# A change to a kernel

A Trainium2 kernel in raw Bass. Each change is traced through the code before it is run; then its result is given, and at the end why.

## The inputs

From the reference program:

~~~python
D_MODEL = 1024
BATCH = 1
SEQ = 256
DEPTH = 2
DEC_BATCH = 8
DEC_SEQ = 8
PAST_LEN = 2048
PAGE_SIZE = 128
D_MIX = 2 * D_MODEL
HG_WIDTH = D_MIX // 2
HG_KDIM = 128
HG_HEADS = HG_WIDTH // HG_KDIM
HG_VDIM = HG_WIDTH // HG_HEADS
HG_CHUNK = 32
LB_FLOOR = 1e-30
M_DINNER = D_MIX - HG_WIDTH
M_HEADDIM = 64
M_HEADS = M_DINNER // M_HEADDIM
M_DSTATE = 128
M_GROUPS = 2
CONV_W = 4
CONV_DIM = M_DINNER + 2 * M_GROUPS * M_DSTATE
M_CHUNK = 64
DT_MIN = 0.001
DT_MAX = 0.1
D_FF = 2816
EPS = 1e-6
PROJ_SIZES = (HG_HEADS * HG_KDIM, HG_HEADS * HG_KDIM, HG_HEADS * HG_VDIM, HG_HEADS * HG_VDIM, M_DINNER, CONV_DIM, M_HEADS)
D_PROJ = sum(PROJ_SIZES)
PROJ_SPLITS = tuple(int(s) for s in np.cumsum(PROJ_SIZES)[:-1])
kernel_name = "hymba_hgrn2_mamba2_macaron_step"
_drawn_inputs = setup_inputs
def setup_inputs(seed: int = 0) -> dict:
    key = jax.random.key(seed)
    ks = jax.random.split(key, 24)
    f32 = jnp.float32
    def nrm(k, shape, fan):
        return jax.random.normal(k, shape, f32) * (fan ** -0.5)
    def gauss(k, shape, s=1.0):
        return jax.random.normal(k, shape, f32) * s
    dt = jnp.exp(jax.random.uniform(ks[9], (DEPTH, M_HEADS), f32) * (math.log(DT_MAX) - math.log(DT_MIN)) + math.log(DT_MIN))
    return {
        "x_prompt": gauss(ks[0], (BATCH, SEQ, D_MODEL)),
        "x_sample": gauss(ks[1], (DEC_BATCH, DEC_SEQ, D_MODEL)),
        "state_hgrn": gauss(ks[2], (DEPTH, DEC_BATCH, HG_HEADS, HG_KDIM, HG_VDIM), 0.5),
        "state_ssm": gauss(ks[3], (DEPTH, DEC_BATCH, M_HEADS, M_HEADDIM, M_DSTATE), 0.5),
        "state_conv": gauss(ks[4], (DEPTH, DEC_BATCH, CONV_W - 1, CONV_DIM)),
        "w_in": nrm(ks[5], (DEPTH, D_MODEL, D_PROJ), D_MODEL),
        "hg_lb_logits": gauss(ks[6], (DEPTH, HG_HEADS * HG_KDIM)),
        "conv_w": nrm(ks[7], (DEPTH, CONV_W, CONV_DIM), CONV_W),
        "conv_b": gauss(ks[8], (DEPTH, CONV_DIM), 0.02),
        "dt_bias": dt + jnp.log(-jnp.expm1(-dt)),
        "a_log": jnp.log(jax.random.uniform(ks[10], (DEPTH, M_HEADS), f32, minval=1.0, maxval=16.0)),
        "d_skip": 1.0 + gauss(ks[11], (DEPTH, M_HEADS), 0.1),
        "hg_norm_w": 1.0 + gauss(ks[12], (DEPTH, HG_WIDTH), 0.05),
        "ssm_norm_w": 1.0 + gauss(ks[13], (DEPTH, M_DINNER), 0.05),
        "w_out": nrm(ks[14], (DEPTH, D_MIX, D_MODEL), D_MIX),
        "ffn1_w_gate": nrm(ks[15], (DEPTH, D_MODEL, D_FF), D_MODEL),
        "ffn1_w_up": nrm(ks[16], (DEPTH, D_MODEL, D_FF), D_MODEL),
        "ffn1_w_down": nrm(ks[17], (DEPTH, D_FF, D_MODEL), D_FF),
        "ffn2_w_gate": nrm(ks[18], (DEPTH, D_MODEL, D_FF), D_MODEL),
        "ffn2_w_up": nrm(ks[19], (DEPTH, D_MODEL, D_FF), D_MODEL),
        "ffn2_w_down": nrm(ks[20], (DEPTH, D_FF, D_MODEL), D_FF),
        "norm_gain": 1.0 + gauss(ks[21], (DEPTH, 6, D_MODEL), 0.05),
    }
def setup_inputs(seed=0):
    import zlib
    import numpy as np
    out = dict(_drawn_inputs(seed))
    spreads = {}
    factors = {}
    for name, (base, spread) in spreads.items():
        noise = np.random.default_rng([zlib.crc32(name.encode()), seed]).standard_normal(out[name].shape)
        drawn = base * np.exp(spread * noise) if base else spread * noise
        out[name] = __import__('jax').numpy.asarray(drawn.astype(out[name].dtype))
    for name, factor in factors.items():
        out[name] = (out[name] * factor).astype(out[name].dtype)
    return out
~~~

## The kernel

This version passes the check below. Parts that the changes do not touch are left out, as marked.

~~~python
from contextlib import ExitStack
import concourse.bass as bass
from concourse import mybir
F32 = mybir.dt.float32
F32R = mybir.dt.float32r
I32 = mybir.dt.int32
U8 = mybir.dt.uint8
ACT = mybir.ActivationFunctionType
ALU = mybir.AluOpType
ds = bass.ds
P = 128
LAYERS = 2
D = 1024
DT_ = D // P
SEQ = 256
NB, SL = 8, 8
NS = NB * SL
T = SEQ + NS
FF = 2816
FT = FF // P
KD = 128
HH_ = 8
HG = 4
MH, HD = 16, 64
PAIRS = MH // 2
CT = 12
CW = 4
PADP = CW - 1 + SEQ
PADS = CW - 1 + SL
XBW = PADP + NB * PADS
CVW = XBW - (CW - 1)
# ... lines 32 to 36 left out
UNIT = 2048
U_UP1 = 0
U_DOWN1 = U_UP1 + FT
U_IN = U_DOWN1 + FT // 2
U_OUT = U_IN + 26
U_UP2 = U_OUT + 8
U_DOWN2 = U_UP2 + FT
UNITS = U_DOWN2 + FT // 2
# ... lines 45 to 51 stand in the diff
NROW_A = 84
PROWC_AT = 128
TILES = ((0, 128), (128, 128), (256, 64))
TURNS = (0, 2, 1)
# ... lines 56 to 60 left out
    def __init__(self, ctx, nc, name, per_layer, before=0):
        self.sem = ctx.enter_context(nc.semaphore(name))
        self.per_layer, self.before = per_layer, before
    def after(self, l, n):
        return l * self.per_layer + (n + self.before)
# ... lines 66 to 68 left out
def build(nc, a, o, ctx):
    base = (nc.sbuf_base + 31) // 32 * 32
    top = nc.sbuf_usable_end
    def place(name, shape, dtype, at):
        size = 4 if dtype in (F32, F32R, I32) else 1
        n = size
        for s in shape[1:]:
            n *= s
        assert at + n <= top, (name, at + n, top)
        return nc.alloc_sbuf_tensor_at(name, shape, dtype, offset=at), (at + n + 31) // 32 * 32
    at = base
    X, at = place("X", [P, DT_, T], F32, at)
    at_xh = at
    XH, at = place("XH", [P, DT_, T], F32R, at)
    at_xl = at
    XL, at = place("XL", [P, DT_, T], F32R, at)
    at_hh = at
    HH, at = place("HH", [P, FT, T], F32R, at)
    at_hl = at
    HL, at = place("HL", [P, FT, T], F32R, at)
    RAW, at = place("RAW", [P, 2, UNIT], F32, at)
    WH, at = place("WH", [P, 2, UNIT], F32R, at)
    WL, at = place("WL", [P, 2, UNIT], F32R, at)
    IDENT, at = place("IDENT", [P, P], F32, at)
    ONES, at = place("ONES", [P, P], F32, at)
    TRI, at = place("TRI", [P, P], F32, at)
    USTR, at = place("USTR", [P, P], F32, at)
    TRI8, at = place("TRI8", [NS, NS], F32, at)
    USTR8, at = place("USTR8", [NS, NS], F32, at)
    TRI8P, at = place("TRI8P", [NS, P], F32, at)
    MASK, at = place("MASK", [P, 8, P], U8, at)
    BLK4, at = place("BLK4", [NS, NB // 2], F32, at)
    SEL, at = place("SEL", [P, HG, P], F32, at)
    PALL, at = place("PALL", [P, LAYERS, C_END], F32, at)
    PAR, at = place("PAR", [P, C_END], F32, at)
    EPST, at = place("EPST", [P, 1], F32, at)
    FREE, at = place("FREE", [P, 1], F32, at)
    FREEV, at = place("FREEV", [P, 1], F32, at)
    ROOT, at = place("ROOT", [P, T], F32, at)
    RINV, at = place("RINV", [P, T], F32, at)
    WDT, at = place("WDT", [P, DT_, MH], F32, at)
    DTT, at = place("DTT", [P, 3, MH], F32, at)
    DTW, at = place("DTW", [P, 5, 3, MH], F32, at)
    AT, at = place("AT", [P, 3, MH], F32, at)
    REM, at = place("REM", [P, 4, MH], F32, at)
    CUMS, at = place("CUMS", [P, 3, MH], F32, at)
# ... lines 115 to 135 left out
    YROW, _ = place("YROW", [P, 3, D], F32, at_sg)
# ... lines 137 to 140 left out
    PRE1, _ = place("PRE1", [P, HG, T], F32, at_hh + 8 * T * 4)
    KF1, _ = place("KF1", [P, HG, T], F32, at_hh + 12 * T * 4)
    QF1, _ = place("QF1", [P, HG, T], F32, at_hl + 8 * T * 4)
    VF1, _ = place("VF1", [P, HG, T], F32, at_hl + 12 * T * 4)
    GO1, _ = place("GO1", [P, HG, T], F32, at_hl + 4 * T * 4)
    SUF, e = place("SUF", [P, HG, T], F32, e)
    at_w = e
    W, e = place("W", [P, 2, HG, T], F32, e)
    SQO, _ = place("SQO", [P, HG, T], F32, at_w)
    RTO, _ = place("RTO", [P, T], F32, at_w + HG * T * 4)
# ... lines 151 to 159 stand in the diff
    tail = 16 * T * 4
    SIN0, e0 = place("SIN0", [P, NB, KD], F32, at_hh + tail)
    SIN1, e1 = place("SIN1", [P, NB, KD], F32, at_hl + tail)
    S1, e0 = place("S1", [P, HG, KD], F32, e0)
    S2, e1 = place("S2", [P, HG, KD], F32, e1)
    assert e0 <= at_hl and e1 <= at_hl + FT * T * 4
# ... lines 166 to 172 stand in the diff
    DTX, e = place("DTX", [P, 3, MH * HD], F32, e)
    BTOK, e = place("BTOK", [P, 3, 2 * P], F32, e)
    GM, em = place("GM", [P, 3, 2, P], F32, at_hh + tail + NB * KD * 4)
# ... lines 176 to 182 stand in the diff
    SIN = (SIN0, SIN1, SIN2)
    HSIN2 = [place(f"HSIN2{g}", [P, NB, KD], F32, at_hh + (4, 12)[g] * T * 4)[0] for g in range(2)]
    HSIN = [(SIN0, SIN1, s) for s in HSIN2]
    CO, _ = place("CO", [27, CT * P], F32, at_hh + 8 * T * 4)
    WX, e3 = place("WX", [P, 3, MH * HD], F32, at_xb)
    HT1, e3 = place("HT1", [P, MH * HD], F32, e3)
    assert e3 <= at_xb + CT * XBW * 4
    ST, e4 = place("ST", [P, 2, 2, 2, P], F32, at_xh)
    STS, e4 = place("STS", [NS, 2, 2, NS], F32, e4)
    DEC, e4 = place("DEC", [P, 2, NB], F32, e4)
    ECX, e4 = place("ECX", [P, 2, MH], F32, e4)
    YX, e4 = place("YX", [P, 2, 2, HD], F32, e4)
    SP, e4 = place("SP", [P, 2, P], F32, e4)
    assert e4 <= at_xl
    HTS, e5 = place("HTS", [P, NB, P], F32, at_xl)
    BMK, e5 = place("BMK", [NS, NB // 2, P], F32, e5)
    CUMT, e5 = place("CUMT", [32 + MH, T], F32, e5)
    CM, e5 = place("CM", [P, 2, 2, P], F32, e5)
    assert e5 <= at_hh
    SQS, _ = place("SQS", [P, PAIRS, T], F32, at_xb)
    PS = ctx.enter_context(nc.psum_tensor("PS", [P, 8, 512], F32))
    def gain(l, i, k):
        return PALL[:, l, C_GAIN + 8 * i + k:C_GAIN + 8 * i + k + 1]
    def col(c):
        return PAR[:, c:c + 1]
    def sig(name, per_layer=0, before=0):
        return Signal(ctx, nc, name, per_layer, before)
# ... lines 210 to 252 left out
    vturn_ready = sig("vturn_ready", 2 * 3)
    vtok_ready = sig("vtok_ready", 2 * 3)
    kturn_ready = sig("kturn_ready", 2 * 3)
    ktok_ready = sig("ktok_ready", 2 * 3)
# ... lines 257 to 262 left out
    hs_stored = tuple(sig(f"hs_stored{s}", 2 * 16 * n, 16) for s, n in enumerate(SLOT_HEADS))
    vm_ready = sig("vm_ready", HH_)
    upd_ready = sig("upd_ready", HH_)
# ... lines 266 to 276 left out
    gor_ready = sig("gor_ready", 4)
# ... lines 278 to 291 left out
    xb_ready = sig("xb_ready", 12)
    z_ready = sig("z_ready", 4)
    acc_ready = sig("acc_ready", CT)
    tap_ready = sig("tap_ready", 3 * CT)
    xc_ready = sig("xc_ready", 6)
    cs_ready = sig("cs_ready", 2)
    csturn_ready = sig("csturn_ready", 1)
    co_ready = sig("co_ready", 1)
    co_stored = sig("co_stored", 32)
# ... lines 301 to 319 left out
    ecx_ready = sig("ecx_ready", 1)
# ... lines 321 to 327 left out
    ssm_new = sig("ssm_new", PAIRS)
# ... lines 329 to 334 stand in the diff
    ysn_ready = sig("ysn_ready", PAIRS)
# ... lines 336 to 341 left out
    def unit(u0, i=None, step=2):
        if i is None:
            return u0 % 2, u0, u0 // 2
        return u0 % 2, i * step + u0, i * (step // 2) + u0 // 2
    @block.sync
    def _(sp):
        sp.dma_start(XROW[:, 0:2, :], a["x_prompt"][0].rearrange("(n p) d -> p n d", p=P)).then_inc(x_rows_in.sem, 16)
        sp.dma_start(XROW[0:NS, 2, :], a["x_sample"].rearrange("b t d -> (b t) d")).then_inc(x_rows_in.sem, 16)
        def fetch_columns(l, w, u, c0):
            slot, n, _ = u
# ... lines 352 to 354 left out
        def fetch_rows(l, w, u, r0):
            slot, n, _ = u
# ... lines 357 to 379 left out
        for l in range(LAYERS):
# ... lines 381 to 389 left out
            for s in hs_stored:
                sp.wait_ge(s.sem, s.after(l, s.per_layer))
            ssm_state_in(l, 0)
            ssm_state_in(l, 1)
# ... lines 394 to 400 stand in the diff
                if i + 3 < PAIRS:
# ... lines 402 to 406 left out
        for c in range(4):
            d = slice(2 * P * c, 2 * P * c + 2 * P)
            sp.wait_ge(yout_ready.sem, 2 * c + 2)
            sp.dma_start(o["y_prompt"][0, :, d].rearrange("(n p) d -> p n d", p=P), YROW[:, 0:2, d]).then_inc(y_stored.sem, 16)
            sp.dma_start(o["y_sample"].rearrange("b t d -> (b t) d")[:, d], YROW[0:NS, 2, d]).then_inc(y_stored.sem, 16)
        sp.wait_ge(y_stored.sem, 128)
    @block.gpsimd
    def _(pool):
# ... lines 415 to 429 left out
        def hgrn(l, g):
# ... lines 431 to 439 left out
            for h in range(HG):
# ... lines 441 to 449 left out
                if g == 1 and h == 0:
                    nc.gpsimd.memset(XB[:, :, 0:CW - 1], 0.0).then_inc(zeros_ready.sem, 1)
                pool.wait_ge(qs_ready.sem, qs_ready.after(l, g * 4 + h + 1))
                s = HSIN[g][h % 3]
                nc.gpsimd.tensor_tensor(
                    s[:], s[:],
                    PROJ[g][0][:, h, SEQ + SL - 1:T:SL].rearrange("p (b o) -> p b o", o=1).broadcast_to([P, NB, KD]),
                    ALU.mult).then_inc(decayed.sem, 1)
        def blocked_keys(g):
            nc.gpsimd.tensor_tensor(
# ... lines 460 to 466 stand in the diff
            nc.gpsimd.tensor_copy(
# ... lines 468 to 474 stand in the diff
                nc.gpsimd.tensor_tensor(
                    WX[0:tn, n, :].rearrange("p (h d) -> p h d", d=HD),
                    DTX[0:tn, n, :].rearrange("p (h d) -> p h d", d=HD),
                    REM[0:tn, n, :].rearrange("p (h o) -> p h o", o=1).broadcast_to([tn, MH, HD]),
                    ALU.mult).then_inc(wx_ready.sem, 1)
            nc.gpsimd.tensor_tensor(
                WXB[:].rearrange("p (h d) -> p h d", d=HD), DTX[:, 0, :].rearrange("p (h d) -> p h d", d=HD),
                REM[:, 3, :].rearrange("p (h o) -> p h o", o=1).broadcast_to([P, MH, HD]), ALU.mult).then_inc(wx_ready.sem, 1)
# ... lines 483 to 519 left out
    def _(act):
        def copy(out, in_, scale=1.0):
            return nc.scalar.activation(out, in_, ACT.Copy, scale=scale)
# ... lines 523 to 527 left out
        def ahead(u):
            return u[0], u[1] + 2, u[2] + 1
# ... lines 530 to 640 left out
        def conv_input(l, j):
# ... lines 642 to 646 left out
            copy(XB[:, 2 * j:2 * j + 2, CW - 1:PADP], PS[:, 6:8, 0:SEQ]).then_inc(xb_ready.sem, 1)
            copy(XB[:, 2 * j:2 * j + 2, PADP:].rearrange("p c (b j) -> p c b j", j=PADS)[:, :, :, CW - 1:],
                 PS[:, 6:8, SEQ:T].rearrange("p c (b j) -> p c b j", j=SL)).then_inc(xb_ready.sem, 1)
        def values(l, g):
            for j, n in enumerate(TURNS):
                tn = TILES[n][1]
                act.wait_ge(vturn_ready.sem, vturn_ready.after(l, g * 3 + j + 1))
                copy(VTOK[0:tn, n, :], PS[0:tn, 4 + j % 2, :]).then_inc(vtok_ready.sem, 1)
        def newest_tap(l, q):
            if q == 0:
                act.wait_ge(pads_ready.sem, pads_ready.after(l, 3))
                act.wait_ge(zeros_ready.sem, zeros_ready.after(l, 1))
# ... lines 659 to 677 stand in the diff
                for j, half in HALVES[place]:
                    if half and j <= LAST_UNIT[g]:
                        projected(l, 1, j) if g == 0 else conv_input(l, j) if j < 6 else gate(l, 0)
# ... lines 681 to 687 left out
            if g == 1:
                act.wait_ge(cturn_ready.sem, cturn_ready.after(l, 1))
                for c in range(3):
                    copy(XB[:, c::3, PADP:].rearrange("p q (b j) -> p q b j", j=PADS)[:, :, :, 0:CW - 1],
                         PS[:, 5, c * 96:(c + 1) * 96].rearrange("p (b j q) -> p q b j", b=NB, q=4)).then_inc(pads_ready.sem, 1)
# ... lines 693 to 699 stand in the diff
            copy(S1[:], PS[:, 4, :].rearrange("p (h v) -> p h v", v=KD)).then_inc(s1_ready.sem, 1)
            act.wait_ge(s2_ready.sem, s2_ready.after(l, g + 1))
            act.dma_start(o["hgrn_prompt"][ds(l, 1), 0, ds(g * 4, 4)].rearrange("o h k v -> k (o h) v"),
# ... lines 703 to 708 stand in the diff
                    newest_tap(l, 0)
                act.wait_ge(snew_ready.sem, snew_ready.after(l, g * 4 + h + 1))
                act.dma_start(o["hgrn_sample"][ds(l, 1), :, ds(g * 4 + h, 1)].rearrange("o b h k v -> k (o b h) v"),
                              HSIN[g][h % 3][:]).then_inc(hs_stored[h % 3].sem, 16)
# ... lines 713 to 731 stand in the diff
                        act.wait_ge(dt_step.sem, dt_step.after(l, 4))
                        nc.scalar.activation(DTW[r, 2, n], DTW[r, 1, n], ACT.Exp).then_inc(dt_exp.sem, 1)
                    else:
                        act.wait_ge(dt_exp.sem, dt_exp.after(l, 2))
# ... lines 736 to 749 stand in the diff
            nc.scalar.activation(REM[:, 3], PS[:, 1, 48:64], ACT.Exp).then_inc(rem_ready.sem, 1)
            nc.scalar.activation(ECX[:], PS[:, 1, 80:144].rearrange("p (n c) -> p n c", c=32)[:, :, 0:MH], ACT.Exp).then_inc(ecx_ready.sem, 1)
            for r in (slice(0, MH), slice(32, 32 + MH)):
# ... lines 753 to 758 stand in the diff
                                     ).then_inc(e_ready.sem, 1)
                act.wait_ge(span_ready.sem, span_ready.after(l, 2 * i + 2))
                nc.scalar.activation(STS[:, i % 2].rearrange("p h t -> p (h t)"), STS[:, i % 2].rearrange("p h t -> p (h t)"), ACT.Exp
# ... lines 762 to 764 left out
                for h in range(2):
# ... lines 766 to 783 stand in the diff
                if i:
                    act.wait_ge(yx_raw.sem, yx_raw.after(l, i))
                copy(HTS[:].rearrange("p (c b) n -> p c (b n)", c=2), PS[:, 6:8, :]).then_inc(hts_ready.sem, 1)
# ... lines 787 to 789 left out
                for s in range(2):
                    for h in range(2):
                        c = P * s + HD * h
                        copy(YX[:, s, h], PS[:, 1, c:c + HD], ECX[:, s, 2 * i + h:2 * i + h + 1]).then_inc(yx_ready.sem, 1)
                act.wait_ge(sp_stored[i % 2].sem, sp_stored[i % 2].after(l, i // 2 * 16))
# ... lines 795 to 800 stand in the diff
            split_hi(l, unit(U_OUT + 2))
# ... lines 802 to 809 stand in the diff
                copy(HH[:, 8 + 2 * c:10 + 2 * c, :], Z[:, 2 * c:2 * c + 2]).then_inc(yh_ready.sem, 1)
# ... lines 811 to 844 left out
    def _(dve):
        V = nc.vector
        def split_lo(l, u):
            slot, n, _ = u
            dve.wait_ge(hi_ready.sem, hi_ready.after(l, n) + 1)
            V.tensor_tensor(WL[:, slot, :], RAW[:, slot, :], WH[:, slot, :].bitcast(F32), ALU.subtract).then_inc(lo_ready.sem, 1)
        def ahead(u):
            return u[0], u[1] + 2, u[2] + 1
# ... lines 853 to 891 left out
        t0, tn = TILES[1]
# ... lines 893 to 1023 left out
        def decays(l, g):
            pre, kf = PROJ[g][0:2]
            dve.wait_ge(fsig_ready.sem, fsig_ready.after(l, g * 4 + 4))
            for h in range(HG):
                w = [col(g * 4 + (b + h)) for b in (C_OML, C_LBF)]
                V.tensor_scalar(pre[:, h], pre[:, h], w[0], w[1], ALU.mult, ALU.add).then_inc(fk_ready.sem, 1)
                V.tensor_scalar(kf[:, h], kf[:, h], w[0], None, ALU.mult).then_inc(fk_ready.sem, 1)
        def older_tap(l, q, j):
            for c in range(4):
                k = 4 * q + c
                if j == 0:
# ... lines 1035 to 1041 stand in the diff
            dve.wait_ge(hgz_ready.sem, hgz_ready.after(l, g * 3 + 3))
            dve.wait_ge(fk_ready.sem, fk_ready.after(l, g * 8 + 8))
            dve.wait_ge(q_ready.sem, q_ready.after(l, g * 2 + 2))
            w1, w2 = halves(W[:, 1], 1)
            V.tensor_tensor(w1, halves(kf[:], 1)[0], halves(SUF[:], 1)[0], ALU.mult).then_inc(w_ready.sem, 1)
            V.tensor_tensor(w2, halves(qf[:], 1)[1], halves(pre[:], 1)[1], ALU.mult).then_inc(w_ready.sem, 1)
        def hgrn(l, g):
            PRE, KF, QF, _, GO = PROJ[g]
            def beside(place):
                for j, half in HALVES[place]:
                    if half and j <= LAST_UNIT[g]:
                        split_lo(l, ahead(unit(U_IN + 8 + 8 * g + j)))
            if g:
                first_weighted(l, g)
            for i, m in enumerate(LEVELS, 1):
                w1, w2 = halves(W[:, i % 2], m)
                k1, _ = halves(KF[:], m)
                _, q2 = halves(QF[:], m)
                s1, _ = halves(SUF[:], m)
# ... lines 1061 to 1086 left out
            for h in range(HG):
# ... lines 1088 to 1092 left out
                dve.wait_ge(decayed.sem, decayed.after(l, g * 4 + h + 1))
                dve.wait_ge(upd_ready.sem, upd_ready.after(l, g * 4 + h + 1))
# ... lines 1095 to 1104 stand in the diff
                h = slice(2 * j, 2 * j + 2)
                V.tensor_tensor(GO[:, h], GO[:, h], PS[:, 4:6, 0:T], ALU.mult).then_inc(gor_ready.sem, 1)
            dve.wait_ge(gor_ready.sem, gor_ready.after(l, g * 2 + 2))
            for h in range(HG):
                V.scalar_tensor_tensor(SQO[:, h], PS[:, h, 0:T], col(C_HGN + 4 * g + h), GO[:, h],
                                       ALU.mult, ALU.mult).then_inc(ohg_ready.sem, 1)
            beside(13)
# ... lines 1112 to 1118 stand in the diff
                V.tensor_tensor(DTW[r, 0, n], PS[r, 7, 0:48].rearrange("p (n h) -> p n h", h=MH)[:, n],
                                PAR[r, C_DTB:C_DTB + MH].rearrange("p (o h) -> p o h", o=1).broadcast_to([r.stop, n.stop - n.start, MH]),
                                ALU.add).then_inc(dt_step.sem, 1)
# ... lines 1122 to 1140 left out
        def spans(l, i):
# ... lines 1142 to 1146 left out
            for n, (t0, tn) in enumerate(TILES):
                for h in range(2):
                    q = V.tensor_scalar(ST[:, i % 2, n, h] if n < 2 else STS[:, i % 2, h], PS[0:tn, 4 + h, t0:t0 + tn],
                                        CUMS[0:tn, n, 2 * i + h:2 * i + h + 1], 0.0, ALU.subtract, ALU.min)
# ... lines 1151 to 1162 stand in the diff
                b = 3 if j == 1 else 0
                V.tensor_tensor(DTX[0:tn, n, :].rearrange("p (h d) -> p h d", d=HD),
                                PS[0:tn, b:b + 2, :].rearrange("p b (h d) -> p (b h) d", d=HD),
                                DTT[0:tn, n, :].rearrange("p (h o) -> p h o", o=1).broadcast_to([tn, MH, HD]),
# ... lines 1167 to 1172 left out
            def weigh(i):
# ... lines 1174 to 1179 left out
                V.tensor_tensor(s, s, GM[0:NS, 2, g:g + 1, 0:NS].broadcast_to([NS, 2, NS]), ALU.mult).then_inc(st_ready.sem, 1)
            weigh(0)
            for i in range(PAIRS):
# ... lines 1183 to 1187 left out
                V.tensor_tensor(s, s, PS[:, 2:4, :], ALU.add).then_inc(ssm_new.sem, 1)
# ... lines 1189 to 1191 left out
                V.scalar_tensor_tensor(XC[:, i], XC[:, i], col(C_DSK + i), PS[:, 0, 0:T], ALU.mult, ALU.add).then_inc(ydone.sem, 1)
            dve.wait_ge(z_ready.sem, z_ready.after(l, 4))
# ... lines 1194 to 1203 stand in the diff
            for c in range(4):
# ... lines 1205 to 1211 left out
        for l in range(LAYERS):
            V.tensor_copy(PAR[:].rearrange("p (o c) -> p o c", o=1), PALL[:, ds(l, 1), :]).then_inc(par_ready.sem, 1)
# ... lines 1214 to 1239 left out
    def _(pe):
        pe.wait_ge(consts_done.sem, 1)
        pe.wait_ge(x_rows_in.sem, 32)
        for n, (t0, tn) in enumerate(TILES):
# ... lines 1244 to 1254 left out
        for _ in range(2):
# ... lines 1256 to 1261 left out
        def by_columns(l, u, banks):
            slot, n, _ = u
            pe.wait_ge(lo_ready.sem, lo_ready.after(l, n) + 1)
            for s, b in enumerate(banks):
                for k in range(DT_):
                    q = dense(PS[:, b, 0:T], slot, k * 256 + s * P, XH[:, k], XL[:, k], k == 0, k == DT_ - 1)
            q.then_inc(unit_done.sem, 1)
# ... lines 1269 to 1350 left out
        def turn(src, n, bank, sem):
            t0, tn = TILES[n]
            for h in range(HG):
                q = pe.transpose(PS[0:tn, bank, h * KD:(h + 1) * KD], src[:, h, t0:t0 + tn], IDENT[:])
            q.then_inc(sem.sem, 1)
# ... lines 1356 to 1377 left out
        def hgrn(l, g):
            def beside(place):
                for j, half in HALVES[place]:
                    if j <= LAST_UNIT[g]:
                        u = 8 * g + j
                        if half == 0:
                            s, n = evacuated(l, u)
                            pe.wait_ge(s.sem, s.after(l, n))
                        half_unit(l, unit(U_IN + 8 + u), 6 + half, half)
            pe.wait_ge(v_ready.sem, v_ready.after(l, g * 2 + 2))
            if g == 0:
# ... lines 1389 to 1402 stand in the diff
                if i == 1:
                    pe.wait_ge(vtok_ready.sem, vtok_ready.after(l, g * 3 + 3))
# ... lines 1405 to 1411 left out
            if g == 1:
                for c in range(3):
                    q = pe.transpose(PS[:, 5, c * 96:(c + 1) * 96], CROW[:, c * P:(c + 1) * P], IDENT[0:96, 0:96])
                q.then_inc(cturn_ready.sem, 1)
# ... lines 1416 to 1424 stand in the diff
                pe.wait_ge(ktok_ready.sem, ktok_ready.after(l, g * 3 + 2 * n + 1))
# ... lines 1426 to 1432 left out
            for h in range(HG):
# ... lines 1434 to 1442 left out
                for r in range(2):
                    for j in range(4):
                        p = slice(32 * j, 32 * j + 32)
                        q = pe.matmul(PS[p, h, T:T + P], QM[:, r, h, p], HSIN[g][s][:, 2 * j + r], start=False, stop=(r == 1),
                                      skip_group_check=True)
# ... lines 1448 to 1459 left out
                pe.matmul(PS[:, h, SEQ:T].rearrange("p (j c) -> p j c", c=2 * SL), YT[:, h % 2],
                          IDENT[:].rearrange("p (j c) -> p j c", c=32)[:, :, 0:2 * SL], start=False, stop=True,
                          skip_group_check=True).then_inc(o_ready.sem, 1)
# ... lines 1463 to 1469 left out
            for j in range(2):
                if j:
                    pe.wait_ge(gor_ready.sem, gor_ready.after(l, g * 2 + 1))
# ... lines 1473 to 1487 stand in the diff
                u = USTR if n < 2 else USTR8
# ... lines 1489 to 1498 left out
            def running_sums(i):
# ... lines 1500 to 1502 left out
                for h in range(2):
                    r = slice(32 * h, 32 * h + MH)
# ... lines 1505 to 1513 stand in the diff
            for j, n in enumerate(TURNS):
# ... lines 1515 to 1533 left out
            for g in range(2):
                q = pe.matmul(PS[:, g, :], BTOK[:, 0, g * P:(g + 1) * P], WX[:, 0, g * 512:(g + 1) * 512], start=True, stop=True)
# ... lines 1536 to 1546 stand in the diff
                cc = slice(i * P, (i + 1) * P)
# ... lines 1548 to 1581 left out
                for n, (t0, tn) in enumerate(TILES):
                    for h in range(2):
                        c = (2 * i + h) * HD
                        pe.matmul(PS[HD * h:HD * h + HD, 0, t0:t0 + tn], DTX[0:tn, n, c:c + HD],
                                  ST[:, i % 2, n, h] if n < 2 else STS[:, i % 2, h], start=(n == 0), stop=(n == 0),
                                  skip_group_check=True)
                pe.wait_ge(yx_ready.sem, yx_ready.after(l, 4 * i + 2))
                pe.matmul(PS[:, 0, P:SEQ], YX[:, 0].rearrange("p h d -> p (h d)"), IDENT[:], start=False, stop=True,
                          skip_group_check=True)
                pe.wait_ge(yx_ready.sem, yx_ready.after(l, 4 * i + 4))
                pe.matmul(PS[:, 0, SEQ:T].rearrange("p (j c) -> p j c", c=2 * SL), YX[:, 1].rearrange("p h d -> p (h d)"),
                          IDENT[:].rearrange("p (j c) -> p j c", c=32)[:, :, 0:2 * SL], start=False, stop=True,
                          skip_group_check=True).then_inc(y_ready.sem, 1)
            pe.wait_ge(ohl_ready.sem, ohl_ready.after(l, 2))
            pe.wait_ge(ydone.sem, ydone.after(l, PAIRS))
# ... lines 1597 to 1608 stand in the diff
            by_rows(l, unit(U_OUT + 3), 6)
# ... lines 1610 to 1646 left out
~~~

## The check

Each version is built for the chip and then run in the instruction-level simulator with its race detector on. The run must end, and the outputs must be finite and agree with the reference within bounds. A version can fail by a data race, a semaphore race, a deadlock, NaN or inf, wrong values, a read of memory that it has not written, or a refusal by the build. The simulator fills memory that was never written with NaN and refuses most reads of bytes that still belong to an earlier tile.

## Change 1, to the kernel above

~~~diff
--- before.py
+++ after.py
@@ -45,7 +45,7 @@
 LEVELS = (1, 2, 4, 8, 16, 32, 64)
 SLOT_HEADS = (2, 1, 1)
 HALVES = (((0, 0),), ((0, 1),), ((1, 0),), ((1, 1),), ((2, 0),), ((2, 1),), ((3, 0),), ((3, 1),), ((4, 0),), ((4, 1),), ((5, 0),), ((5, 1),),
-          ((6, 0),), ((6, 1),), ((7, 0), (7, 1)))
+          ((6, 0),), ((6, 1),), ((7, 0),), ((7, 1),))
 LAST_UNIT = (7, 6)
 C_GAIN, C_HGN, C_SSN, C_CB, C_CW, C_LBF, C_OML, C_DSK, C_DTB, C_A, C_END = (
     0, 48, 56, 64, 76, 124, 132, 140, 148, 164, 180)
@@ -151,9 +151,11 @@
     QM, _ = place("QM", [P, 2, HG, P], F32, e)
     VF0, e = place("VF0", [P, HG, T], F32, e)
     PROJ = ((PRE0, KF0, QF0, VF0, GO0), (PRE1, KF1, QF1, VF1, GO1))
+    at_apr = e
     APR, e = place("APR", [P, 2, HG, P], F32, e)
     ASM, e = place("ASM", [NS, HG, NS], F32, e)
     VTOK, e = place("VTOK", [P, 3, HG * KD], F32, e)
+    at_ktok = e
     KTOK, e = place("KTOK", [P, 3, HG * KD], F32, e)
     VM, e = place("VM", [NS, NB // 2, KD], F32, e)
     YT, e = place("YT", [P, 2, KD], F32, e)
@@ -166,7 +168,13 @@
     at_xb = arena
     XB, e = place("XB", [P, CT, XBW], F32, arena)
     at_acc = e
-    ACC, e = place("ACC", [P, 2, 4, XBW], F32, e)
+    ACC0, _ = place("ACC0", [P, 4, XBW], F32, at_acc)
+    ACC1, ea = place("ACC1", [P, 4, XBW], F32, at_apr)
+    ACC2, ea = place("ACC2", [P, 4, XBW], F32, ea)
+    assert ea <= at_ktok
+    ACC = (ACC0, ACC1, ACC2)
+    e = at_acc + 2 * 4 * XBW * 4
+    e = (e + 31) // 32 * 32
     XC, e = place("XC", [P, CT, T], F32, e)
     Z, _ = place("Z", [P, PAIRS, T], F32, at_hl + 8 * T * 4)
     at_dtx = e
@@ -176,7 +184,7 @@
     assert em <= at_hl
     CROW, ec = place("CROW", [NB * 3 * 4, CT * P // 4], F32, at_hh + tail + (NB + HG) * KD * 4)
     assert ec <= at_hl
-    CS, e2 = place("CS", [P, CT, 27], F32, at_acc)
+    CS, _ = place("CS", [P, CT, 27], F32, at_ktok)
     SIN2, e6 = place("SIN2", [P, NB, KD], F32, at_acc)
     WXB, e6 = place("WXB", [P, MH * HD], F32, e6)
     assert e6 <= at_acc + 2 * 4 * XBW * 4
@@ -329,6 +337,7 @@
     sp_stored = (sig("sp_stored0", 4 * 16, 16), sig("sp_stored1", 4 * 16, 16))
     yz_ready = sig("yz_ready", 2)
     sqs_ready = sig("sqs_ready", 2)
+    sqssum_ready = sig("sqssum_ready", 4)
     sstat_ready = sig("sstat_ready", 1)
     sroot_ready = sig("sroot_ready", 2)
     srinv_ready = sig("srinv_ready", 1)
@@ -394,7 +403,7 @@
             for i in range(2):
                 fetch_rows(l, a["w_out"], unit(U_OUT, i), i * 512)
                 fetch_rows(l, a["w_out"], unit(U_OUT + 1, i), i * 512 + 256)
-            sp.wait_ge(csturn_ready.sem, csturn_ready.after(l, 1))
+            sp.wait_ge(xc_ready.sem, xc_ready.after(l, 2))
             ssm_state_in(l, 2)
             for i in range(PAIRS):
                 ssm_states_out(l, i)
@@ -460,7 +469,8 @@
                 BMK[:], BTOK[0:NS, 2, g * P:(g + 1) * P].rearrange("p (o v) -> p o v", o=1).broadcast_to([NS, NB // 2, P]),
                 BLK4[:].rearrange("p (b o) -> p b o", o=1).broadcast_to([NS, NB // 2, P]), ALU.mult).then_inc(bmk_ready.sem, 1)
         def mamba(l):
-            pool.wait_ge(xc_ready.sem, xc_ready.after(l, 6))
+            pool.wait_ge(xb_ready.sem, xb_ready.after(l, 12))
+            pool.wait_ge(upd_ready.sem, upd_ready.after(l, 8))
             nc.gpsimd.tensor_tensor(CS[:, :, 0:3], XB[:, :, SEQ:PADP],
                                     ONES[:, 0:1].rearrange("p (a b) -> p a b", a=1).broadcast_to([P, CT, 3]),
                                     ALU.mult).then_inc(cs_ready.sem, 1)
@@ -468,7 +478,7 @@
                 CS[:, :, 3:27].rearrange("p c (b j) -> p c b j", j=3),
                 XB[:, :, PADP:].rearrange("p c (b j) -> p c b j", j=PADS)[:, :, :, SL:]).then_inc(cs_ready.sem, 1)
             pool.wait_ge(rem_ready.sem, rem_ready.after(l, 3))
-            pool.wait_ge(cs_ready.sem, cs_ready.after(l, 2))
+            pool.wait_ge(xc_ready.sem, xc_ready.after(l, 6))
             for j, n in enumerate(TURNS):
                 tn = TILES[n][1]
                 pool.wait_ge(dtx_ready.sem, dtx_ready.after(l, j + 1))
@@ -659,19 +669,19 @@
             act.wait_ge(xb_ready.sem, xb_ready.after(l, 4 * q + 4))
             for c in range(4):
                 k = 4 * q + c
-                nc.scalar.activation(ACC[:, q % 2, c, 0:CVW], XB[:, k, CW - 1:XBW], ACT.Identity, bias=col(C_CB + k),
+                nc.scalar.activation(ACC[q][:, c, 0:CVW], XB[:, k, CW - 1:XBW], ACT.Identity, bias=col(C_CB + k),
                                      scale=col(C_CW + 3 * CT + k)).then_inc(acc_ready.sem, 1)
         def conv_silu(l, q):
             act.wait_ge(tap_ready.sem, tap_ready.after(l, 12 * q + 12))
-            nc.scalar.activation(XC[:, 4 * q:4 * q + 4, 0:SEQ], ACC[:, q % 2, :, 0:SEQ], ACT.Silu).then_inc(xc_ready.sem, 1)
+            nc.scalar.activation(XC[:, 4 * q:4 * q + 4, 0:SEQ], ACC[q][:, :, 0:SEQ], ACT.Silu).then_inc(xc_ready.sem, 1)
             nc.scalar.activation(
                 XC[:, 4 * q:4 * q + 4, SEQ:].rearrange("p c (b j) -> p c b j", j=SL),
-                ACC[:, q % 2, :, PADP:].rearrange("p c (b j) -> p c b j", j=PADS)[:, :, :, 0:SL], ACT.Silu).then_inc(xc_ready.sem, 1)
+                ACC[q][:, :, PADP:].rearrange("p c (b j) -> p c b j", j=PADS)[:, :, :, 0:SL], ACT.Silu).then_inc(xc_ready.sem, 1)
         def gate(l, j):
             u = unit(U_IN + 22 + j)
             act.wait_ge(unit_done.sem, unit_done.after(l, u[1]) + 1)
             split_hi(l, ahead(u))
-            b = 6 - 2 * (j % 2)
+            b = 4 if j == 1 else 6
             nc.scalar.activation(Z[:, 2 * j:2 * j + 2, :], PS[:, b:b + 2, 0:T], ACT.Silu).then_inc(z_ready.sem, 1)
         def hgrn(l, g):
             def beside(place):
@@ -693,7 +703,7 @@
             for j, n in enumerate(TURNS):
                 tn = TILES[n][1]
                 act.wait_ge(kturn_ready.sem, kturn_ready.after(l, g * 3 + j + 1))
-                copy(KTOK[0:tn, n, :], PS[0:tn, j % 2, :]).then_inc(ktok_ready.sem, 1)
+                copy(KTOK[0:tn, n, :], PS[0:tn, j, :]).then_inc(ktok_ready.sem, 1)
             if g == 1:
                 hgrn_state_in(l, 1, 2)
             act.wait_ge(sp1_ready.sem, sp1_ready.after(l, g + 1))
@@ -703,6 +713,8 @@
                           S2[:]).then_inc(s2_stored.sem, 16)
             for h in range(HG):
                 beside(9 + h)
+                if h == 3:
+                    nc.scalar.preload_act_table_set("natural_log_exp_and_others")
                 act.wait_ge(o_ready.sem, o_ready.after(l, g * 4 + h + 1))
                 nc.scalar.activation(SQO[:, h], PS[:, h, 0:T], ACT.Square).then_inc(sqo_ready.sem, 1)
                 if g == 1 and h == 0:
@@ -713,19 +725,22 @@
                 if h == 0:
                     hgrn_state_in(l, g, 3)
             act.wait_ge(ostat_ready.sem, ostat_ready.after(l, g + 1))
-            nc.scalar.preload_act_table_set("natural_log_exp_and_others")
             nc.scalar.activation(RTO[:], PS[:, 4, 0:T], ACT.Ln, bias=EPST[:], scale=1.0 / KD).then_inc(oroot_ready.sem, 1)
             act.wait_ge(oroot_ready.sem, oroot_ready.after(l, g + 1))
             nc.scalar.activation(RTO[:], RTO[:], ACT.Exp, scale=-0.5).then_inc(orinv_ready.sem, 1)
+            if g == 1:
+                newest_tap(l, 1)
+                newest_tap(l, 2)
             beside(13)
             act.wait_ge(ohg_ready.sem, ohg_ready.after(l, g * 4 + 4))
             if g == 1:
                 act.wait_ge(hs_stored[2].sem, hs_stored[2].after(l, 16))
             copy(HH[:, 4 * g:4 * g + 4, :], SQO[:]).then_inc(ohh_ready.sem, 1)
-            beside(14)
+            beside(15)
             if g == 0:
                 values(l, 1)
         def softplus(l):
+            nc.scalar.preload_act_table_set("natural_log_exp_and_others")
             for f in range(2):
                 for r, n in ROWS:
                     if f == 0:
@@ -736,14 +751,8 @@
                         nc.scalar.activation(DTW[r, 3, n], DTW[r, 2, n], ACT.Ln, bias=1.0).then_inc(dt_exp.sem, 1)
         def mamba(l):
             act.wait_ge(ohl_ready.sem, ohl_ready.after(l, 2))
+            conv_silu(l, 0)
             gate(l, 1)
-            newest_tap(l, 1)
-            conv_silu(l, 0)
-            gate(l, 2)
-            act.wait_ge(xc_ready.sem, xc_ready.after(l, 2))
-            newest_tap(l, 2)
-            conv_silu(l, 1)
-            gate(l, 3)
             act.wait_ge(remp_ready.sem, remp_ready.after(l, 1))
             for k, (r, n) in enumerate(ROWS):
                 nc.scalar.activation(REM[r, n], PS[r, 1, 0:48].rearrange("p (n h) -> p n h", h=MH)[:, n], ACT.Exp).then_inc(rem_ready.sem, 1)
@@ -753,6 +762,16 @@
                 copy(CUMT[r, :], PS[r, 0, 0:T]).then_inc(cum_ready.sem, 1)
             for r, n in ROWS:
                 copy(CUMS[r, n], PS[r, 1, 64:112].rearrange("p (n h) -> p n h", h=MH)[:, n]).then_inc(cum_ready.sem, 1)
+            conv_silu(l, 1)
+            gate(l, 2)
+            conv_silu(l, 2)
+            act.wait_ge(hs_stored[2].sem, hs_stored[2].after(l, 32))
+            act.wait_ge(csturn_ready.sem, csturn_ready.after(l, 1))
+            copy(CO[:].rearrange("p (b c) -> p b c", b=3), PS[0:27, 0:3, :]).then_inc(co_ready.sem, 1)
+            act.wait_ge(co_ready.sem, co_ready.after(l, 1))
+            act.dma_start(o["conv_prompt"][ds(l, 1), 0].rearrange("o j c -> (o j) c"), CO[0:3, :]).then_inc(co_stored.sem, 16)
+            act.dma_start(o["conv_sample"][ds(l, 1)].rearrange("o b j c -> (o b j) c"), CO[3:27, :]).then_inc(co_stored.sem, 16)
+            gate(l, 3)
             def decays(i):
                 act.wait_ge(span_ready.sem, span_ready.after(l, 2 * i + 1))
                 nc.scalar.activation(ST[:, i % 2].rearrange("p n h t -> p (n h t)"), ST[:, i % 2].rearrange("p n h t -> p (n h t)"), ACT.Exp
@@ -766,18 +785,12 @@
                     r = slice(HD * h, HD * h + HD)
                     nc.scalar.activation(DEC[r, i % 2], PS[r, 4 + h, SEQ + SL - 1:T:SL], ACT.Exp).then_inc(e_ready.sem, 1)
             decays(0)
-            conv_silu(l, 2)
             for j, n in enumerate(TURNS):
                 tn = TILES[n][1]
                 act.wait_ge(xturn_ready.sem, xturn_ready.after(l, j + 1))
                 copy(BTOK[0:tn, n, :], PS[0:tn, 5 if j == 1 else 2, 0:2 * P]).then_inc(btok_ready.sem, 1)
             act.wait_ge(ht1p_ready.sem, ht1p_ready.after(l, 1))
             copy(HT1[:].rearrange("p (g c) -> p g c", g=2), PS[:, 0:2, :]).then_inc(ht1_ready.sem, 1)
-            act.wait_ge(csturn_ready.sem, csturn_ready.after(l, 1))
-            copy(CO[:].rearrange("p (b c) -> p b c", b=3), PS[0:27, 5:8, :]).then_inc(co_ready.sem, 1)
-            act.wait_ge(co_ready.sem, co_ready.after(l, 1))
-            act.dma_start(o["conv_prompt"][ds(l, 1), 0].rearrange("o j c -> (o j) c"), CO[0:3, :]).then_inc(co_stored.sem, 16)
-            act.dma_start(o["conv_sample"][ds(l, 1)].rearrange("o b j c -> (o b j) c"), CO[3:27, :]).then_inc(co_stored.sem, 16)
             act.wait_ge(ecx_ready.sem, ecx_ready.after(l, 1))
             for i in range(PAIRS):
                 act.wait_ge(hts_turned.sem, hts_turned.after(l, i + 1))
@@ -795,6 +808,7 @@
                 copy(SP[:, i % 2], PS[:, 1, 2 * P:3 * P]).then_inc(spn_ready.sem, 1)
                 if i + 1 < PAIRS:
                     decays(i + 1)
+            nc.scalar.preload_act_table_set("natural_log_exp_and_others")
             for g in range(2):
                 act.wait_ge(yz_ready.sem, yz_ready.after(l, g + 1))
                 nc.scalar.activation(SQS[:, 4 * g:4 * g + 4], Z[:, 4 * g:4 * g + 4], ACT.Square).then_inc(sqs_ready.sem, 1)
@@ -802,8 +816,10 @@
             split_hi(l, unit(U_OUT + 3))
             act.wait_ge(sstat_ready.sem, sstat_ready.after(l, 1))
             for b, t, n in SPARE:
-                nc.scalar.activation(SQS[:, 0:2, t:t + n], PS[:, b:8:4, T:T + n], ACT.Sqrt, bias=EPST[:], scale=2.0 / D
+                nc.scalar.activation(SQS[:, 0:2, t:t + n], PS[:, b:8:4, T:T + n], ACT.Ln, bias=EPST[:], scale=2.0 / D
                                      ).then_inc(sroot_ready.sem, 1)
+            act.wait_ge(sroot_ready.sem, sroot_ready.after(l, 2))
+            nc.scalar.activation(SQS[:, 0:2], SQS[:, 0:2], ACT.Exp, scale=-0.5).then_inc(srinv_ready.sem, 1)
             act.wait_ge(co_stored.sem, co_stored.after(l, 32))
             for c in range(4):
                 act.wait_ge(ysn_ready.sem, ysn_ready.after(l, 2 * c + 2))
@@ -1035,7 +1051,7 @@
                     dve.wait_ge(acc_ready.sem, acc_ready.after(l, k + 1))
                 else:
                     dve.wait_ge(tap_ready.sem, tap_ready.after(l, 12 * q + 4 * (j - 1) + c + 1))
-                acc = ACC[:, q % 2, c, 0:CVW]
+                acc = ACC[q][:, c, 0:CVW]
                 V.scalar_tensor_tensor(acc, XB[:, k, j:j + CVW], col(C_CW + CT * j + k), acc, ALU.mult, ALU.add).then_inc(tap_ready.sem, 1)
         def first_weighted(l, g):
             pre, kf, qf = PROJ[g][0:3]
@@ -1095,10 +1111,11 @@
                 s = HSIN[g][h % 3][:].rearrange("p (c b) v -> p c (b v)", c=2)
                 V.tensor_tensor(s, s, PS[:, 4:6, :], ALU.add).then_inc(snew_ready.sem, 1)
                 beside(9 + h)
-                if g == 1 and h < 3:
-                    older_tap(l, 0, h)
             if g == 0:
                 decays(l, 1)
+            else:
+                for j in range(3):
+                    older_tap(l, 0, j)
             dve.wait_ge(go_ready.sem, go_ready.after(l, g * 2 + 2))
             for j in range(2):
                 dve.wait_ge(obc_ready.sem, obc_ready.after(l, g * 2 + j + 1))
@@ -1112,7 +1129,7 @@
             dve.wait_ge(ohh_ready.sem, ohh_ready.after(l, g + 1))
             c = slice(4 * g, 4 * g + 4)
             V.tensor_tensor(HL[:, c, :], SQO[:], HH[:, c, :].bitcast(F32), ALU.subtract).then_inc(ohl_ready.sem, 1)
-            beside(14)
+            beside(15)
         def dt_first(l):
             dve.wait_ge(dtp_ready.sem, dtp_ready.after(l, 1))
             for r, n in ROWS:
@@ -1151,12 +1168,12 @@
                 if n:
                     q.then_inc(span_ready.sem, 1)
         def mamba(l):
-            split_lo(l, ahead(unit(U_IN + 23)))
             for q in (1, 2):
                 for j in range(3):
                     older_tap(l, q, j)
-                split_lo(l, ahead(unit(U_IN + 23 + q)))
+                split_lo(l, ahead(unit(U_IN + 22 + q)))
             spans(l, 0)
+            split_lo(l, ahead(unit(U_IN + 25)))
             for j, n in enumerate(TURNS):
                 tn = TILES[n][1]
                 dve.wait_ge(xturn_ready.sem, xturn_ready.after(l, j + 1))
@@ -1194,10 +1211,15 @@
             dve.wait_ge(ydone.sem, ydone.after(l, PAIRS))
             for g in range(2):
                 V.tensor_tensor(Z[:, 4 * g:4 * g + 4], XC[:, 4 * g:4 * g + 4], Z[:, 4 * g:4 * g + 4], ALU.mult).then_inc(yz_ready.sem, 1)
+            for g in range(2):
+                dve.wait_ge(sqs_ready.sem, sqs_ready.after(l, g + 1))
+                s = SQS[:, 4 * g:4 * g + 2]
+                V.tensor_tensor(s, s, SQS[:, 4 * g + 2:4 * g + 4], ALU.add).then_inc(sqssum_ready.sem, 1)
+            for g in range(2):
+                dve.wait_ge(sqssum_ready.sem, sqssum_ready.after(l, g + 1))
+                V.tensor_tensor(SQS[:, 4 * g], SQS[:, 4 * g], SQS[:, 4 * g + 1], ALU.add).then_inc(sqssum_ready.sem, 1)
             split_lo(l, unit(U_OUT + 2))
             split_lo(l, unit(U_OUT + 3))
-            dve.wait_ge(sroot_ready.sem, sroot_ready.after(l, 2))
-            V.reciprocal(SQS[:, 0:2], SQS[:, 0:2]).then_inc(srinv_ready.sem, 1)
             dve.wait_ge(srinv_ready.sem, srinv_ready.after(l, 1))
             for k in range(PAIRS):
                 V.scalar_tensor_tensor(Z[:, k], Z[:, k], col(C_SSN + k), SQS[:, k // 4], ALU.mult, ALU.mult).then_inc(ysn_ready.sem, 1)
@@ -1389,14 +1411,14 @@
                 pe.wait_ge(go_ready.sem, go_ready.after(l, 1))
             if g:
                 pe.wait_ge(gor_ready.sem, gor_ready.after(l, 2 * g))
-            for j, n in enumerate(TURNS):
-                if j == 2:
-                    pe.wait_ge(vtok_ready.sem, vtok_ready.after(l, g * 3 + 1))
-                turn(PROJ[g][3][:], n, 4 + j % 2, vturn_ready)
+            for j, n in enumerate(TURNS[:2]):
+                turn(PROJ[g][3][:], n, 4 + j, vturn_ready)
             pe.wait_ge(fk_ready.sem, fk_ready.after(l, g * 8 + 8))
             pe.wait_ge(q_ready.sem, q_ready.after(l, g * 2 + 2))
             pe.wait_ge(ohg_ready.sem, ohg_ready.after(l, g * 4))
             scores(l, g, 0)
+            pe.wait_ge(vtok_ready.sem, vtok_ready.after(l, g * 3 + 1))
+            turn(PROJ[g][3][:], TURNS[2], 4, vturn_ready)
             beside(0)
             for i in range(1, 8):
                 pe.wait_ge(w_ready.sem, w_ready.after(l, g * 16 + 2 * i))
@@ -1416,9 +1438,7 @@
             beside(7)
             pe.wait_ge(w_ready.sem, w_ready.after(l, g * 16 + 16))
             for j, n in enumerate(TURNS):
-                if j == 2:
-                    pe.wait_ge(ktok_ready.sem, ktok_ready.after(l, g * 3 + 1))
-                turn(W[:, 1], n, j % 2, kturn_ready)
+                turn(W[:, 1], n, j, kturn_ready)
             beside(8)
             pe.wait_ge(picked.sem, picked.after(l, g * 8 + 8))
             for n, s in enumerate((sp1_ready, sp2_ready)):
@@ -1473,15 +1493,10 @@
                 for s in range(2):
                     q = pe.matmul(PS[:, 4 + s, 0:T], SEL[:, 2 * j + s], RTO[:], start=True, stop=True)
                 q.then_inc(obc_ready.sem, 1)
-            beside(14)
+                beside(14 + j)
         def mamba(l):
-            for j in range(1, 4):
-                b = 6 - 2 * (j % 2)
-                if j == 1:
-                    pe.wait_ge(gor_ready.sem, gor_ready.after(l, 4))
-                else:
-                    pe.wait_ge(z_ready.sem, z_ready.after(l, j - 1))
-                by_columns(l, unit(U_IN + 22 + j), (b, b + 1))
+            pe.wait_ge(gor_ready.sem, gor_ready.after(l, 4))
+            by_columns(l, unit(U_IN + 23), (4, 5))
             pe.wait_ge(ohg_ready.sem, ohg_ready.after(l, 8))
             pe.wait_ge(dt_step.sem, dt_step.after(l, 20))
             for n, (t0, tn) in enumerate(TILES):
@@ -1505,9 +1520,18 @@
                     c = 32 * h + 2 * i + h
                     q = pe.matmul(PS[:, 4 + h, 0:T], IDENT[r, c:c + 1].broadcast_to([MH, P]), CUMT[r, :], start=True, stop=True)
                 q.then_inc(seg_ready.sem, 1)
-            pe.wait_ge(z_ready.sem, z_ready.after(l, 4))
+            pe.wait_ge(z_ready.sem, z_ready.after(l, 1))
+            by_columns(l, unit(U_IN + 24), (6, 7))
             pe.wait_ge(cum_ready.sem, cum_ready.after(l, 4))
+            pe.wait_ge(cs_ready.sem, cs_ready.after(l, 2))
+            for c in range(CT):
+                q = pe.transpose(PS[0:27, c // 4, (c % 4) * P:(c % 4 + 1) * P], CS[:, c, :], IDENT[:])
+            q.then_inc(csturn_ready.sem, 1)
+            pe.wait_ge(z_ready.sem, z_ready.after(l, 2))
             running_sums(0)
+            pe.wait_ge(z_ready.sem, z_ready.after(l, 3))
+            by_columns(l, unit(U_IN + 25), (6, 7))
+            pe.wait_ge(co_ready.sem, co_ready.after(l, 1))
             pe.wait_ge(xc_ready.sem, xc_ready.after(l, 6))
             pe.wait_ge(z_ready.sem, z_ready.after(l, 4))
             pe.wait_ge(rem_ready.sem, rem_ready.after(l, 3))
@@ -1536,11 +1560,6 @@
             q.then_inc(ht1p_ready.sem, 1)
             pe.wait_ge(gm_ready.sem, gm_ready.after(l, 3))
             pe.wait_ge(btok_ready.sem, btok_ready.after(l, 3))
-            pe.wait_ge(cs_ready.sem, cs_ready.after(l, 2))
-            for c in range(CT):
-                q = pe.transpose(PS[0:27, 5 + c // 4, (c % 4) * P:(c % 4 + 1) * P], CS[:, c, :], IDENT[:])
-            q.then_inc(csturn_ready.sem, 1)
-            pe.wait_ge(co_ready.sem, co_ready.after(l, 1))
             pe.wait_ge(wx_ready.sem, wx_ready.after(l, 3))
             for i in range(PAIRS):
                 g = i // 4
@@ -1597,12 +1616,11 @@
             pe.wait_ge(spn_ready.sem, spn_ready.after(l, PAIRS))
             by_rows(l, unit(U_OUT), 0, first=True)
             by_rows(l, unit(U_OUT + 1), 2)
-            pe.wait_ge(sqs_ready.sem, sqs_ready.after(l, 2))
+            pe.wait_ge(sqssum_ready.sem, sqssum_ready.after(l, 4))
             for g in range(2):
                 for b, t, n in SPARE:
-                    for k in range(4):
-                        q = pe.matmul(PS[:, b + 4 * g, T:T + n], ONES[:], SQS[:, 4 * g + k, t:t + n], start=False, stop=(k == 3),
-                                      skip_group_check=True)
+                    q = pe.matmul(PS[:, b + 4 * g, T:T + n], ONES[:], SQS[:, 4 * g, t:t + n], start=False, stop=True,
+                                  skip_group_check=True)
             q.then_inc(sstat_ready.sem, 1)
             pe.wait_ge(sroot_ready.sem, sroot_ready.after(l, 2))
             by_rows(l, unit(U_OUT + 2), 4)
~~~

### Trace

1. Hunks in order.
- `HALVES`: unit 7's halves become places 14 and 15.
- Placement: `ACC0` at `at_acc`, `ACC1`/`ACC2` over `APR`/`ASM`/`VTOK`, `CS` over `KTOK`.
- New `sqssum_ready` (4 per layer).
- SP: the SIN2 load waits `xc_ready` 2.
- Pool: `CS` is built earlier, behind `xb_ready` 12 and `upd_ready` 8; `xc_ready` 6 replaces its own `cs_ready` wait.
- ACT: taps and SiLU use `ACC[q]`; gate banks 6/4/6/6; K turns use banks 0, 1, 2; table preloads move; taps 1 and 2 move into hgrn; mamba reordered; `CO` comes from banks 0:3; Ln/Exp replaces Sqrt.
- DVE: older taps move; split order changes; SQS sums added; reciprocal removed.
- PE: third V turn after `scores(l, g, 0)`; K-turn wait removed; `beside(14 + j)`; units 24 and 25 and the conv turn moved; one stat matmul per slice.

2. Bytes. `XBW` = 259 + 88 = 347, so one ACC is 4·347·4 = 5552, rounded to 5568. `APR` 4096 + `ASM` 1024 + `VTOK` 6144 = 11264. ACC1 and ACC2 end at about 11136, so `assert ea <= at_ktok` holds. `CS` is 12·27·4 = 1296, within `KTOK`'s 6144. `e = at_acc + 2 * 4 * XBW * 4` keeps XC in place.

3. Can taps 1 and 2 overwrite live APR, ASM or VTOK? ACT writes them after `ostat_ready`, and before that it has waited `o_ready` 8 and `snew_ready` 8 for the layer. The output matmuls are therefore finished, matmuls completing in program order by the Trainium skill's TensorE page. `snew_ready` 8 follows DVE's `upd_ready` 8 wait, so the VM chain is past too. Closed for layer 0's readers.

4. Does APR carry something from one layer to the next, such as zeros above the diagonal? The picks into APR are in left-out lines. If each group writes all of APR at level 0, nothing is lost; if it is zeroed only once, layer 1 reads remnants. No printed line decides it; a residual risk.

5. ACC data. Tap q waits `xb_ready` 4q+4; `conv_input(5)` runs at place 11, before h = 3 ends, so 12 is reached on ACT itself. Tap 0 has already waited for pads and zeros covering all chunks. The SiLU's last sample column is 259+77+7 = 343, under `CVW` = 344. No unwritten column is read.

6. ACC0 against SIN2 and WXB. SIN2 takes 4096 bytes of ACC0; `xc_ready` 2 comes from the second SiLU reading ACC0, after `tap_ready` 12. WXB takes bytes 4096 to 8192; Pool writes it behind `xc_ready` 6. Both closed.

7. `CS` over KTOK: `upd_ready` 8 puts the KTOK matmuls behind it. Its sources are columns 256..258 and the last three of each sample block, all written by the 12 `xb_ready` copies. Is WX, lying over XB, now racing with Pool's CS reads? PE waits `cs_ready` 2 before the conv turn, the X turns follow, DVE increments `dtx_ready`, and Pool waits for that before WX. Ordered through other engines.

8. V turns. Turns 0 and 1 use banks 4 and 5; turn 2 reuses bank 4 after `vtok_ready` 1. PE now needs `fk_ready`, `q_ready` and `ohg_ready` before turn 2, while ACT's `values` waits for it. For g = 1, `values(l, 1)` follows `beside(15)`, ACT's last projection, and `decays(l, 1)` runs on DVE without it, so no cycle. The call for g = 0 is left out. The `i == 1` wait on `vtok_ready` 3 suggests odd levels use 3 to 5 and even ones 0 to 2, which leaves bank 4 free at level 0.

9. K turns add bank 2 with no pick wait printed in front of it; `picked` 8 is waited only afterwards. Does level 7 sit in bank 2? Under the layout step 8 suggests, level 7 is in 3 to 5 and level 6 in 0 to 2, so bank 2 has the same condition as banks 0 and 1. `scores` is left out; consistent, not proved.

10. Places 14 and 15. PE at place 14 waits for unit 6's evacuation, done by ACT in `beside(13)` before its `ohg_ready` wait. Unit 7's low split happened with unit 5. Then `gor_ready` 1 and place 15 follow; ACT and DVE handle half 1 at 15. No cycle, and banks 6/7 differ from the broadcast's 4/5.

11. Mamba, by hand. Unit 23 uses 4/5 after `gor_ready` 4. ACT: SiLU 0, gate 1 (z = 2), REM, CUMT, CUMS. PE: unit 24 in 6/7 after z = 1, its low half split at `beside(13)`; bank 7's dt reads precede `dt_step` 20. The conv turn writes 0 to 2 after `cum_ready` 4, which lies behind the REM and ECX reads on FIFO ScalarE; bank 2's readers precede `ohg_ready` 8. `running_sums(0)` takes 4/5 after z = 2.

12. DVE: taps 1, split 25 (needs gate 1), taps 2, split 26 (needs gate 2), spans 0, split 27 (needs gate 3). ACT: SiLU 1, gate 2, SiLU 2, CO, gate 3, `decays(0)`. Gate 2 needs unit 24; unit 25 needs z = 3 and split 25; gate 3 needs unit 25; spans need running sums only. Every edge points backwards.

13. CO occupies HH bytes 10240 to 16384 and meets HSIN2[1] at 15360. The new `hs_stored[2].after(l, 32)` covers its store. PE's `co_ready` wait precedes the X turns that reuse 0 to 2.

14. Removing the later `co_ready` wait also removes an implied "HT1 was copied out of banks 0/1". In the pair loop bank 1's consumers and HTS come after ACT's `HT1` copy; the waits before PE's bank 1 write lie in left-out lines. HT1 has its own `ht1_ready`, so a reader of HT1 has a signal to use. Not contradicted.

15. Stat sums. Squares give 8 slices; DVE adds 4g+2..3 into 4g..4g+1 after `sqs_ready`, then 4g+1 into 4g after `sqssum_ready` g+1. That is 4 increments, and PE waits 4. The ONES matmul over 4g gives the 512-wide sum, and scale 2/D = 1/512. ACT's Ln overwrites slices 0 and 1 after `sstat_ready`; Exp waits `sroot_ready` 2; DVE waits `srinv_ready` 1. exp(−0.5 ln v) is the wanted reciprocal root, and slice k // 4 is right. One `start=False` matmul follows the bit state the former first one did.

16. Preloads change only when tables load. Ln and Exp share `natural_log_exp_and_others`, and Identity is a filler on the Trainium skill's account, Square likely too.

17. No printed line gives a failure. The riskiest new access is taps 1 and 2 over APR and VTOK, closed within a layer by `o_ready` 8 and `snew_ready` 8. What remains is whether APR must keep zeros between layers, then the unseen banks of `scores` and the `ht1_ready` wait. The forecast is a pass, with wrong values or a race as the alternatives.

Verdict before the run: it passes the check (chance of passing: 74 in 100).

### Result

The version failed with a data race.

~~~text
RaceCondition: Single-core race (core 0)
WRITE(ECX_145) without proper synchronization with prior op READ(XH_50) which is PE instruction #3202, but this WRITE is only synchronized with PE instructions through #3189.
Prior Instruction I-7230 :  PE Matmult out=[dt.float32@PS_set+3072:[[4096, 128], [1, 320]]] in=[dt.float32r@XH_50_set+1280:[[2560, 128], [1, 320]], dt.float32r@WH_55_set+3072:[[4096, 128], [1, 128]]] start_tensor_calc=False stop_tensor_calc=False tile_size=(128, 128) tile_position=(0, 0) 
Current Instruction I-1453 : ACT Activation out=[dt.float32@ECX_145_set:[[32, 128], [1, 32]]] in=[dt.float32@PS_set+592:[[4096, 128], [32, 2], [1, 16]], 0, 1, 0] func=ActivationFunctionType.Exp  update:S[ecx_ready]++1
~~~

## Trying a fix

The earlier read is PE's: `XH` at 1280 is tile 4, `PS` at 3072 is bank 6, and `WH` at 3072 is slot 1, so it is unit `U_IN + 24`. The later write is ACT's `ECX`. `ECX` starts 4096 + 1024 + 64 bytes past `at_xh`, element 1296, inside tile 4. The old order put gates 2 and 3 before it; the change moved them after `remp_ready`. `CUMT`, over `XL`, likely shares the slip, and `spans(l, 0)` writes `ST` and `STS` over `XH` before unit 25, which now follows `running_sums(0)`. A repair needs bytes outside `XH` and `XL` for `ECX` and `CUMT`, and a wait for unit 25 before `spans`. Delaying ACT's copies would hold up the conv turn into banks 0 to 2.

~~~diff
--- before.py
+++ after.py
@@ -181,4 +181,6 @@
     DTX, e = place("DTX", [P, 3, MH * HD], F32, e)
     BTOK, e = place("BTOK", [P, 3, 2 * P], F32, e)
+    CUMT, e = place("CUMT", [32 + MH, T], F32, e)
+    ECX, e = place("ECX", [P, 2, MH], F32, e)
     GM, em = place("GM", [P, 3, 2, P], F32, at_hh + tail + NB * KD * 4)
     assert em <= at_hl
@@ -199,5 +201,4 @@
     STS, e4 = place("STS", [NS, 2, 2, NS], F32, e4)
     DEC, e4 = place("DEC", [P, 2, NB], F32, e4)
-    ECX, e4 = place("ECX", [P, 2, MH], F32, e4)
     YX, e4 = place("YX", [P, 2, 2, HD], F32, e4)
     SP, e4 = place("SP", [P, 2, P], F32, e4)
@@ -205,5 +206,4 @@
     HTS, e5 = place("HTS", [P, NB, P], F32, at_xl)
     BMK, e5 = place("BMK", [NS, NB // 2, P], F32, e5)
-    CUMT, e5 = place("CUMT", [32 + MH, T], F32, e5)
     CM, e5 = place("CM", [P, 2, 2, P], F32, e5)
     assert e5 <= at_hh
@@ -1173,4 +1173,5 @@
                     older_tap(l, q, j)
                 split_lo(l, ahead(unit(U_IN + 22 + q)))
+            dve.wait_ge(unit_done.sem, unit_done.after(l, unit(U_IN + 25)[1]) + 1)
             spans(l, 0)
             split_lo(l, ahead(unit(U_IN + 25)))
~~~

`ECX` and `CUMT` leave the projection inputs, and `spans` follows unit 25's last matmul. Unit 25 needs `z_ready` 3 and its low split from q = 1, neither behind `spans`, so no cycle arises. The two tiles add 1408 bytes after `BTOK`; that they fit below `top` and meet only dead hgrn bytes there is likely, resting on left-out placement lines. A further early writer of `XH` or `XL`, such as `CM`'s, could remain. Chance of passing: 70 in 100.

The patched version failed with a data race.

~~~text
RaceCondition: Single-core race (core 0)
WRITE(XC_128) without proper synchronization with prior op READ(ACC1_126) which is Activation instruction #249, but this WRITE is only synchronized with Activation instructions through #239.
Prior Instruction I-1459 : ACT Activation wait:S[tap_ready]>=24 out=[dt.float32@XC_128_set+1280:[[3840, 128], [320, 4], [1, 256]]] in=[dt.float32@ACC1_126_set:[[1388, 128], [347, 4], [1, 256]], 0, 1, 0] func=ActivationFunctionType.Silu  update:S[xc_ready]++1
Current Instruction I-1467 : ACT Activation wait:S[tap_ready]>=36 out=[dt.float32@XC_128_set+2560:[[3840, 128], [320, 4], [1, 256]]] in=[dt.float32@ACC2_127_set:[[1388, 128], [347, 4], [1, 256]], 0, 1, 0] func=ActivationFunctionType.Silu  update:S[xc_ready]++1
~~~

### A second try, on top of the first

The run got past the first message's pair: that fault is gone, and one it hid shows. Both instructions named are ACT's own. The prior one is the prompt half of `conv_silu(l, 1)`, reading `ACC1` and writing `XC` chunk 4 (1280 = 4·320); the current one is that of `conv_silu(l, 2)`, writing `XC` from chunk 8 (2560). The change put `ACC1` at `at_apr`; the message shows those bytes meeting the last third of `XC`, likely because the arenas overlap in left-out placement lines. The second SiLU waits only for `tap_ready` 36; the first ends in `xc_ready`, which ACT no longer waits for. The change deleted its `xc_ready` 2 wait between the SiLUs. Needed is a wait for `xc_ready` 4, covering both reads; moving `ACC1` would cost space.

~~~diff
--- before.py
+++ after.py
@@ -674,4 +674,5 @@
         def conv_silu(l, q):
             act.wait_ge(tap_ready.sem, tap_ready.after(l, 12 * q + 12))
+            act.wait_ge(xc_ready.sem, xc_ready.after(l, 2 * q))
             nc.scalar.activation(XC[:, 4 * q:4 * q + 4, 0:SEQ], ACC[q][:, :, 0:SEQ], ACT.Silu).then_inc(xc_ready.sem, 1)
             nc.scalar.activation(
~~~

The wait counts `xc_ready` 2 before SiLU 1 and 4 before SiLU 2, both raised by ACT itself earlier, so it adds no cycle; at q = 0 it asks only for earlier layers' counts. Data in `XC` is unchanged. `DTX` and `BTOK` come behind `xc_ready` 6. Remaining risk is another hidden overlap later in the layer or in layer 1, such as the new `CUMT` and `ECX` bytes, which rest on unseen lines. Chance of passing: 72 in 100.

The patched version passed the check.

The pass confirms both repairs together, in the check; the patched version was not run on a chip. Putting `CUMT` and `ECX` after `BTOK` was a guess at left-out placement lines, and the pass shows no clash. `spans(l, 0)` no longer overlaps unit 25. No message named `CUMT` or `spans`; those parts of the patch rest on reading the code, and the lines at the head of `spans` are left out. The second fault came with `ACC1`'s placement: the deleted wait for `xc_ready` 2 never covered `conv_silu(l, 1)`.

## Why change 1 failed

A wait orders a write only behind what PE issued before the signal, matmuls completing in program order (the Trainium skill's TensorE page). Before the change `remp_ready` came after units 23 to 25. A chip is harmed too: unit 25 waits for `z_ready` 3, raised after ACT writes ECX, so it reads overwritten XH. The second rule is the check's: here ACT's write over its own earlier read needs a wait on a counted signal or an explicit drain. Both accesses are ACT's, in queue order with gate 2 between them, so the second patch's wait may only quiet the check; the first patch removes the harm to unit 25. Before, XC began past ACC.

The trace in hindsight. The change moved unit 24 past the sums behind `remp_ready`; step 11 checked only its PSUM banks and splits, as if a projection touched nothing else. Step 12's "Every edge points backwards" tested for a cycle, never for overwritten operands. Its "spans need running sums only" speaks of waits; `ST` and `STS` lie over `XH`, so the writes also had to come after unit 25's reads. Asking what unit 25 reads after ACT has written ECX would have settled it from `dense(...)` and `ST ... at_xh`. Step 2 bounded ACC1 and ACC2 by `at_ktok` alone and did not ask which later buffer lies over them, as XC does over ACC1. Step 17's "No printed line gives a failure" is false. Its riskiest access, taps 1 and 2 over APR and VTOK, was not what failed: the same placement drew the second message, through XC. The APR question of step 4 showed no fault; the patched version leaves that placement unchanged and passes.

To carry over. When reads are moved later on an engine, as PE's matmuls were here, check their SBUF operands as well as their banks: find every buffer placed over those operands, and see whether its writer is still ordered after the moved reads. When a buffer is moved, ask the same of every other buffer over its new bytes; the check asks it even where one engine does both accesses.
